# A change to a kernel

A Trainium2 kernel in raw Bass. Each change is traced through the code before it is run; then its result is given, and at the end why.

## The inputs

From the reference program:

~~~python
D_MODEL = 1024
BATCH = 1
SEQ = 256
DEPTH = 2
EPS = 1e-6
PLE_DIM = 256
N_BRANCHES = 4
CONV_CH = 512
CONV_K = 31
SSM_HEADS = 8
SSM_HEAD_DIM = 64
SSM_INNER = SSM_HEADS * SSM_HEAD_DIM
SSM_GROUPS = 2
SSM_STATE = 64
SSM_CONV = 5
SSM_CONV_CH = SSM_INNER + 2 * SSM_GROUPS * SSM_STATE
SSM_CHUNK = 128
ATT_PATTERNS = ((128, 1), (512, 4), (2048, 16))
ATT_GROUPS = len(ATT_PATTERNS)
ATT_HEADS = 8
ATT_HEAD_DIM = 64
ATT_WIDTH = ATT_HEADS * ATT_HEAD_DIM
REL_BUCKETS = 32
REL_MAX_DIST = 1024
FNET_GROUPS = 4
FNET_GROUP_DIM = 128
FNET_WIDTH = FNET_GROUPS * FNET_GROUP_DIM
FFN_DIM = 2816
N_EXPERTS = 8
TOP_K = 2
EXPERT_DIM = 3584
ATT_IN_COLS = 3 * ATT_GROUPS * ATT_WIDTH
CONV_IN_COLS = 2 * CONV_CH
SSM_IN_COLS = SSM_INNER + SSM_CONV_CH + 2 * SSM_HEADS
FNET_IN_COLS = FNET_WIDTH
OFF_CONV = ATT_IN_COLS
OFF_SSM = OFF_CONV + CONV_IN_COLS
OFF_FNET = OFF_SSM + SSM_IN_COLS
IN_COLS = OFF_FNET + FNET_IN_COLS
kernel_name = 'hybrid_parallel_mixer_encoder'
~~~

The reference program's inputs, by name, type and shape:

~~~text
x: float32 [1, 256, 1024]
p: float32 [2, 1, 256, 256]
rel_bias: float32 [32, 24]
norm_mix: float32 [2, 1024]
w_in: float32 [2, 1024, 7440]
conv_dw: float32 [2, 31, 512]
conv_dw_b: float32 [2, 512]
conv_ln_g: float32 [2, 512]
conv_ln_b: float32 [2, 512]
conv_out: float32 [2, 512, 1024]
ssm_conv_w: float32 [2, 5, 768]
ssm_conv_b: float32 [2, 768]
ssm_a_log: float32 [2, 2, 8]
ssm_dt_bias: float32 [2, 2, 8]
ssm_d: float32 [2, 8]
ssm_norm: float32 [2, 512]
ssm_out: float32 [2, 512, 1024]
attn_out: float32 [2, 512, 1024]
fnet_out: float32 [2, 512, 1024]
w_gate: float32 [2, 4, 1024, 1024]
b_gate: float32 [2, 4, 1024]
w_out: float32 [2, 1024, 1024]
norm_ffn: float32 [2, 1024]
ffn_w1: float32 [1, 1024, 2816]
ffn_w3: float32 [1, 1024, 2816]
ffn_w2: float32 [1, 2816, 1024]
moe_router: float32 [1, 1024, 8]
moe_w1: float32 [1, 8, 1024, 3584]
moe_w3: float32 [1, 8, 1024, 3584]
moe_w2: float32 [1, 8, 3584, 1024]
ple_gate: float32 [2, 1024, 1024]
ple_proj: float32 [2, 256, 1024]
final_norm: float32 [1024]
~~~

## The kernel

This version passes the check below. Parts that the changes do not touch are left out, as marked.

~~~python
from contextlib import ExitStack
import math
import numpy as np
import concourse.bass as bass
from concourse import mybir
F32 = mybir.dt.float32
F32R = mybir.dt.float32r
I32 = mybir.dt.int32
U32 = mybir.dt.uint32
ACT = mybir.ActivationFunctionType
ALU = mybir.AluOpType
AX_X = mybir.AxisListType.X
P = 128
D_MODEL = 1024
SEQ = 256
DEPTH = 2
EPS = 1e-6
PLE_DIM = 256
N_BRANCHES = 4
CONV_CH, CONV_K = 512, 31
SSM_HEADS, SSM_HEAD_DIM, SSM_GROUPS, SSM_STATE, SSM_CONV = 8, 64, 2, 64, 5
SSM_INNER = SSM_HEADS * SSM_HEAD_DIM
SSM_CONV_CH = SSM_INNER + 2 * SSM_GROUPS * SSM_STATE
ATT_PATTERNS = ((128, 1), (512, 4), (2048, 16))
ATT_GROUPS, ATT_HEADS, ATT_HEAD_DIM = 3, 8, 64
# ... lines 26 to 31 left out
OFF_SSM = OFF_CONV + 2 * CONV_CH
OFF_DT = OFF_SSM + SSM_INNER + SSM_CONV_CH
OFF_FNET = OFF_DT + 2 * SSM_HEADS
MASKED = -1e30
KT = D_MODEL // P
TT = SEQ // P
CT = CONV_CH // P
XT = SSM_CONV_CH // P
DT = 2 * SSM_HEADS
# ... lines 41 to 45 left out
COLS = BLK // KT
# ... lines 47 to 49 left out
MIX_ROUNDS = 10
DENSE_CHUNKS = FFN_DIM // COLS
EXP_CHUNKS = EXPERT_DIM // COLS
DENSE_ROUNDS = (3 * DENSE_CHUNKS + RING - 1) // RING
PASS_ROUNDS = 3 * EXP_CHUNKS // RING
PLE_BLOCKS = 5
LAYER0_ROUNDS = MIX_ROUNDS + DENSE_ROUNDS + 1
UNIT = BLK // 2
# ... lines 58 to 71 left out
AT = {}
PK = 0
for _name, _n in _PARAMS:
    AT[_name] = PK
# ... lines 76 to 84 left out
FNET, CONV, SSM, ATT = range(4)
BRANCH_OF = (3, 1, 2, 0)
N_PROJ = 59
DTC = 20
SSM_HC = 7
SSM_YC = 6
RC_EXP, RC_MASK = 6, 13
T_XBC, T_Z, T_DT, T_FN, T_V = 8, 14, 18, 19, 23
T_Q = T_V + 12
HB = N_BRANCHES // 2
LATE_BLOCKS = HB * BRANCH_BLOCKS + 4
# ... lines 96 to 101 stand in the diff
    ctx = ExitStack()
    with ctx:
        def sb(name, shape, dt=F32):
            return ctx.enter_context(nc.sbuf_tensor(name, shape, dt))
        def sem(name):
            return ctx.enter_context(nc.semaphore(name))
        scratch = nc.dram_tensor("bias_rows", [ATT_HEADS, ATT_GROUPS, 2 * SEQ], F32)
# ... lines 109 to 113 left out
        mix = sb("mix", [P, KT, SEQ])
        pk = sb("params_sb", [P, PK])
        cst = sb("constants_sb", [P, CK])
        gs = sb("gs", [P, 2, SEQ])
        gt = sb("gt", [P, 2, SEQ])
        xbcp = sb("xbcp", [P, XT, SEQ + 2 * SPAD])
        glu = sb("glu", [P, CT, SEQ + 2 * PAD])
        topi = sb("topi", [P, TT, 8], U32)
        cnt = sb("cnt", [P, 4])
# ... lines 123 to 128 stand in the diff
        glu_a = msb("glu_a", [P, 2, 2, SEQ])
        glu_s = msb("glu_s", [P, 2, 2, SEQ])
        qk = msb("qk", [P, 2 * ATT_GROUPS, HP, SEQ])
        cvfa = msb("cvfa", [P, 2 * CT * SEQ])
        v = msb("v", [P, TT, ATT_GROUPS * ATT_WIDTH])
        ex = msb("ex", [P, 2, 6, P])
        mm_ = msb("mm", [P, 2, 6, P])
        sc = msb("sc", [P, SSM_GROUPS, 6, P])
        ua = msb("ua", [P, 2, 4, P])
        dts = msb("dts", [P, 8, TT * DT])
        dt_ = msb("dt", [P, TT, DT])
# ... lines 140 to 147 left out
        ybr = msb("ybr", [P, N_BRANCHES * CT, SEQ])
# ... lines 149 to 153 left out
        cv = view(cvfa[:, :], 0, [CT, SEQ], "p (c t) -> p c t", c=CT)
        fa = view(cvfa[:, :], CT * SEQ, [2, TT, 2 * P], "p (a t c) -> p a t c", a=2, t=TT)
        cvx = view(glu_a[:, :, :, :], 0, [CT, SEQ], "p (c t) -> p c t", c=CT)
        ys = view(glu_s[:, :, :, :], 0, [TT, SSM_INNER], "p (t c) -> p t c", t=TT)
# ... lines 158 to 160 left out
        xs = view(ybr[:, :, :], 3 * CT * SEQ, [TT, SSM_INNER], "p (t c) -> p t c", t=TT)
        bias = [bias0, view(cvfa[:, :], 0, [TT, GK], "p (t k) -> p t k", t=TT)]
# ... lines 163 to 191 left out
        ps = ctx.enter_context(nc.psum_tensor("ps", [P, 8 * 512], F32))
        def bank(b, lo=0, n=512):
            return ps[:, 512 * b + lo:512 * b + lo + n]
        def par(name, i=0, n=1):
            return pk[:, AT[name] + i:AT[name] + i + n]
        def con(name, i=0, n=P):
            return cst[:, CAT[name] + i:CAT[name] + i + n]
# ... lines 199 to 208 left out
        s_hr = sem("h_tile_ready")
# ... lines 210 to 215 left out
        s_pj = sem("proj_tile_ready")
        s_pf = sem("proj_tile_copied")
        s_glu = sem("glu_ready")
        s_cvw = sem("conv_chain")
# ... lines 220 to 223 left out
        s_lns = sem("ln_sum_ready")
        s_lnc = sem("ln_chain")
# ... lines 226 to 231 left out
        s_xtc = sem("x_transposed_copied")
        s_bc = sem("bc_scores_ready")
        s_sc = sem("bc_scores_masked")
        s_ua = sem("dta_rows_ready")
        s_r = sem("cumsum_ready")
        s_hc = sem("ssm_head_chain")
        s_ex = sem("decay_ready")
        s_mm = sem("ssm_mix_ready")
        s_y = sem("ssm_y_ready")
        s_yh = sem("ssm_head_y_done")
        s_yc = sem("ssm_y_chain")
        s_ya = sem("ssm_sd_ready")
        s_yt = sem("ssm_y_transposed")
        s_ybs = sem("ssm_branch_ready")
# ... lines 246 to 260 left out
        s_sg = sem("gate_ready")
        s_bt = sem("gated_tile")
        s_mz = sem("mix_zeroed")
# ... lines 264 to 302 left out
        s_pg = sem("ple_gate_ready")
        s_pt = sem("ple_term_ready")
        s_out = sem("out_written")
        s_step = sem("pool_step")
        def wait_block(eng, r, j):
            eng.wait_ge(s_loaded[j % RING], (r + (j // RING + 1)) * 16)
# ... lines 309 to 335 left out
        def _(sp):
# ... lines 337 to 339 left out
            sp.dma_start(pk[:, :], pk_in[0]).then_inc(s_pk, 16)
# ... lines 341 to 395 left out
        def _(pe):
            def chain(dst, lhs, rhs):
                for k, (a, b) in enumerate(zip(lhs, rhs)):
                    m = pe.matmul(dst, a, b, start=k == 0, stop=k == len(lhs) - 1)
                return m
# ... lines 401 to 406 left out
            def project(l):
                base = l * N_PROJ
                def room(t):
                    if t >= 4:
                        pe.wait_ge(s_pf, base + (t - 3))
# ... lines 412 to 415 left out
                def product(dst, j, operands, first):
                    for k in range(KT):
                        if first and k % 4 == 0:
                            pe.wait_ge(s_ed, l * (2 * EARLY_BLOCKS) + (2 * j + k // 4 + 1))
# ... lines 420 to 422 left out
                    m.then_inc(s_pj, 1)
# ... lines 424 to 447 left out
                m.then_inc(s_pj, 1)
# ... lines 449 to 451 left out
                    t += 2
                assert t == T_V
                for j in range(11, 17):
# ... lines 455 to 465 stand in the diff
                pe.wait_ge(s_pf, l * N_PROJ + T_Q)
                for g in range(FNET_GROUPS):
                    if g >= 2:
                        pe.wait_ge(s_f1c, l * FNET_GROUPS + (g - 1))
                    for tt in range(TT):
                        m = pe.matmul(bank(4 + g % 2, tt * 2 * P, 2 * P), fu[:, g, tt * P:tt * P + P],
                                      con("dft_ch", 0, 2 * P), start=True, stop=True)
# ... lines 473 to 476 left out
            def fnet_tokens(l, g):
# ... lines 478 to 480 left out
                lhs = [fa[:, g % 2, tt, part * P:part * P + P] for part in range(2) for tt in range(TT)]
                rhs = [con(name, tt * SEQ, SEQ) for name in ("dft_cos", "dft_sin") for tt in range(TT)]
                chain(bank(6 if g % 2 == 0 else 3, 0, SEQ), lhs, rhs).then_inc(s_f2, 1)
            def conv_norm(l, second):
                if second:
# ... lines 486 to 492 stand in the diff
                for tt in range(TT):
                    for c in range(CT):
                        m = pe.transpose(bank(4 + tt, c * P, P), xbc[:, c, tt * P:tt * P + P], con("ident"))
                    m.then_inc(s_xt, 1)
# ... lines 497 to 537 stand in the diff
                r = l * LAYER0_ROUNDS + b
                out_j = PROJ_BLOCKS + 3 * (m_ // 4) + 1
                j = out_j + (1 if m_ % 4 >= 2 else -1)
                if m_ % 2 == 0:
# ... lines 542 to 544 left out
                pe.wait_ge(s_bm, l * (N_BRANCHES * KT) + b * KT + (m_ + 1))
# ... lines 546 to 549 left out
                chain(bank(6 + m_ % 2, SEQ, SEQ), tile_w(j, m_ % 2), [xn[:, k, :] for k in range(KT)]).then_inc(s_br, 1)
            def pair(l, i, half):
                n = l * UNITS + i * 8 + 4 * half
                pe.wait_ge(s_qkp, l * (2 * HP) + i * 4 + (2 * half + 2))
                def scores(u):
                    lo = 64 * (u // TT)
                    if u:
                        pe.wait_ge(s_sb, n + u)
                    for g in range(ATT_GROUPS):
                        m = pe.matmul(bank(4, g * SEQ, SEQ),
                                      qkp[lo:lo + 64, 0, g, (u % TT) * P:(u % TT) * P + P],
                                      qkp[lo:lo + 64, 1, g, :], start=True, stop=True)
# ... lines 562 to 567 stand in the diff
                        m = pe.transpose(bank(2 * (u % 2), b * P, P), sa[:, u % 2, b * P:b * P + P], con("ident"))
                    m.then_inc(s_t, 1)
                def values(u):
                    pe.wait_ge(s_tc, n + (u + 1))
                    chain(bank(2 * (u % 2), GK, 64), [pt[:, u % 2, b * P:b * P + P] for b in range(6)],
                          [v[:, b % 2, bass.ds(i * (2 * P) + (half * P + b // 2 * ATT_WIDTH + 64 * (u // TT)), 64)]
# ... lines 574 to 588 left out
                tile(3)
                transposes(3)
                values(2)
# ... lines 592 to 598 stand in the diff
                        pair(l, i, half)
                pe.wait_ge(s_oc, l * UNITS + UNITS)
                for c in range(CT):
                    for tt in range(TT):
                        m = pe.transpose(bank(c // 2, (c % 2) * SEQ + tt * P, P), ao[:, tt, c * P:c * P + P],
                                         con("ident"))
# ... lines 605 to 611 left out
            def branches(l):
                with pe.Fori(HB, N_BRANCHES) as b:
                    units = l * LATE_UNITS + b * BRANCH_UNITS + (-HB * BRANCH_UNITS)
                    for m_ in range(KT):
                        if m_ >= 4:
                            pe.wait_ge(s_bm, l * (N_BRANCHES * KT) + b * KT + (m_ - 1))
                        else:
                            pe.wait_ge(s_bm, l * (N_BRANCHES * KT) + b * KT + 2)
# ... lines 620 to 637 left out
            def mix_out(l):
                pe.wait_ge(s_bm, (l + 1) * (N_BRANCHES * KT) + 2)
                units = l * LATE_UNITS + HB * BRANCH_UNITS
                for m_ in range(KT):
                    if m_ >= 4:
                        pe.wait_ge(s_hr, l * (2 * KT) + (m_ - 3))
# ... lines 644 to 710 left out
            def experts(passes):
# ... lines 712 to 742 left out
                with pe.Fori(0, n_p) as q:
                    c0 = q * EXP_CHUNKS + DENSE_CHUNKS
                    u0 = q * PASS_UNITS + (DENSE_UNITS + FIRST_UNITS)
                    def step(k, cc, between=None):
# ... lines 747 to 796 left out
            def ple(l, passes):
# ... lines 798 to 801 left out
                for m_ in range(KT):
                    if m_ % 2 == 0:
                        wait_block(pe, r, m_ // 2)
                    if m_ >= 2:
                        pe.wait_ge(s_pt, l * KT + (m_ - 1))
# ... lines 807 to 813 left out
            pe.sem_inc(s_r, 2)
# ... lines 815 to 823 left out
            for j in range(KT):
                norm_sum(0, j)
            with pe.Fori(0, DEPTH) as l:
# ... lines 827 to 836 stand in the diff
                mix_out(l)
                pe.reg_mov(passes, 0)
                with pe.If(l < 1):
# ... lines 840 to 847 left out
        def _(act):
            def squares(ready):
                for j in range(KT):
                    if ready is not None:
                        act.wait_ge(s_hr, ready + (j + 1))
                    act.activation(mix[:, j, :], h[:, j, :], ACT.Square).then_inc(s_sq, 1)
            def norm_root(k):
                act.wait_ge(s_var, k + 1)
                act.activation(rms_t[:, 1, :], rms_t[:, 0, :], ACT.Sqrt).then_inc(s_sd, 1)
            def project(l):
                base = l * N_PROJ
                def tile(t, dst, func=ACT.Copy, rows=(0, SEQ)):
                    act.wait_ge(s_pj, base + (t + 1))
                    act.activation(dst, bank(t % 4, *rows), func).then_inc(s_pf, 1)
                def early_highs(j):
                    if j < EARLY_BLOCKS:
                        if j >= 3:
                            act.wait_ge(s_pj, base + proj_tiles(j - 3))
                        act.wait_ge(s_loaded[j % RING], (l * LAYER0_ROUNDS + (j // RING + 1)) * 16)
                        for u in range(2):
                            act.activation(whi[:, (2 * j + u) % SLOTS, :], ring[:, j % RING, u * UNIT:u * UNIT + UNIT],
                                           ACT.Copy).then_inc(s_eh, 1)
                early_highs(0)
                early_highs(1)
                for k in range(4):
                    act.wait_ge(s_xn, l * (2 * KT) + (2 * k + 2))
                    act.activation((hhi if k < 2 else hlo)[:, k % 2, :, :], xn[:, 2 * k:2 * k + 2, :],
                                   ACT.Copy).then_inc(s_eih, 1)
# ... lines 876 to 905 left out
            def dt_exps(l):
                act.wait_ge(s_dtc, l * DTC + 3)
                act.activation(dts[:, 3, :], dts[:, 2, :], ACT.Exp).then_inc(s_dta, 1)
                act.activation(a_neg[:, :], par("a_log", 0, DT), ACT.Exp).then_inc(s_dta, 1)
            def fnet(l):
                for g in range(FNET_GROUPS):
# ... lines 912 to 914 left out
                    act.activation(fa[:, g % 2, :, :], bank(4 + g % 2).rearrange("p (t c) -> p t c", t=TT),
                                   ACT.Copy).then_inc(s_f1c, 1)
# ... lines 917 to 919 left out
            def fnet_tokens(l, g):
                act.wait_ge(s_f2, l * FNET_GROUPS + (g + 1))
                act.activation(ybr[:, FNET * CT + g, :], bank(6 if g % 2 == 0 else 3, 0, SEQ),
                               ACT.Copy).then_inc(s_f2c, 1)
            def ssm(l):
# ... lines 925 to 961 stand in the diff
                late_inputs(l)
            def gate(l, b, m_, first_bank=6, banks=2):
# ... lines 964 to 971 stand in the diff
                    act.wait_ge(s_am, n + (u + 1))
                    act.activation(sa[:, u % 2, :], sa[:, u % 2, :], ACT.Exp, bias=ast[:, u % 2, 0:1],
                                   accum_out=ast[:, u % 2, 1:2]).then_inc(s_e, 1)
                def copy_t(u):
                    act.wait_ge(s_t, n + (u + 1))
                    act.activation(pt[:, u % 2, :], bank(2 * (u % 2), 0, GK), ACT.Copy).then_inc(s_tc, 1)
# ... lines 978 to 1001 left out
            def late_high(u, r, j):
                act.wait_ge(s_loaded[j % RING], (r + (j // RING + 1)) * 16)
                lo = u % 2 * UNIT
                act.activation(whi[:, u % SLOTS, :], ring[:, j % RING, lo:lo + UNIT], ACT.Copy).then_inc(s_th, 1)
            def late_inputs(l):
                for k in range(4):
                    act.activation(xhi[:, 2 * k:2 * k + 2, :], xn[:, 2 * k:2 * k + 2, :], ACT.Copy).then_inc(s_ih, 1)
# ... lines 1009 to 1012 left out
            def branches(l):
                free_after = (2, 2, 4, 4, 4, 4, 6, 6, 8, 8, 8, 8)
                with act.Fori(HB, N_BRANCHES) as b:
# ... lines 1016 to 1022 left out
                    act.activation(hhi[:, :, :, :].rearrange("p a b t -> p (a b) t"),
                                   ybr[:, bass.ds(b * CT, CT), :], ACT.Copy).then_inc(s_lbh, 1)
# ... lines 1025 to 1030 left out
                act.wait_ge(s_br, (l + 1) * (N_BRANCHES * KT))
                for k in range(4):
                    act.wait_ge(s_bm, l * (N_BRANCHES * KT) + ((N_BRANCHES - 1) * KT + 2 * k + 4))
                    act.activation(xhi[:, 2 * k:2 * k + 2, :], mix[:, 2 * k:2 * k + 2, :], ACT.Copy).then_inc(s_ih, 1)
# ... lines 1035 to 1038 left out
            def high(units, first, u, r, j):
# ... lines 1040 to 1042 left out
                lo = (first + u) % 2 * UNIT
                act.activation(whi[:, slot, :], ring[:, j % RING, lo:lo + UNIT], ACT.Copy).then_inc(s_wh, 1)
# ... lines 1045 to 1047 left out
            def dense():
                for k in range(4):
                    act.wait_ge(s_xn, KT + 2 * k + 2)
                    act.activation(xhi[:, 2 * k:2 * k + 2, :], xn[:, 2 * k:2 * k + 2, :], ACT.Copy).then_inc(s_xh, 1)
                highs(0, 0, 8, MIX_ROUNDS, 0)
                def chunk(c, par_, n, units, r, j, first=False):
# ... lines 1054 to 1061 left out
                    act.activation(hhi[:, par_, :, :], hid[:, :, :], ACT.Copy).then_inc(s_hh, 1)
# ... lines 1063 to 1071 left out
            def route():
                act.wait_ge(s_rc, RC_EXP)
                act.activation(rt[:, :, 1:2], rt[:, :, 0:1], ACT.Exp).then_inc(s_re, 1)
                for j in range(4):
                    act.wait_ge(s_xq, j + 1)
                    tt, half = j // 2, j % 2
                    act.activation(mix[:, tt * 4 + half * 2:tt * 4 + half * 2 + 2, :],
                                   bank(2 * tt + half).rearrange("p (c t) -> p c t", c=2), ACT.Copy).then_inc(s_xqc, 1)
            def experts():
                act.wait_ge(s_rr, 1)
                n_p = act.value_load(passes_sb[0:1, 0:1], min_val=N_EXPERTS, max_val=MAX_PASSES)
                def tokens(n):
                    for j in range(2):
                        act.wait_ge(s_xg, n * 2 + (j + 1))
                        act.activation(xhi[:, 4 * j:4 * j + 4, 0:P], bank(6 + j).rearrange("p (c t) -> p c t", c=4),
                                       ACT.Copy).then_inc(s_xgc, 1)
                def sums(n):
                    act.wait_ge(s_wu, n * PASS_UNITS + (DENSE_UNITS + FIRST_UNITS + SLOTS))
                    act.activation(yx[:, :], ps[:, 4 * 512:6 * 512], ACT.Copy).then_inc(s_edc, 1)
# ... lines 1091 to 1094 left out
                with act.Fori(0, n_p) as q:
# ... lines 1096 to 1098 left out
                    def chunk(k, cc, j, rr):
# ... lines 1100 to 1103 left out
                        if cc == EXP_CHUNKS - 2:
                            act.wait_ge(s_st, q + 1)
                            act.activation(sca[:, :], bank(6, 0, SEQ), ACT.Copy).then_inc(s_stc, 1)
                        act.wait_ge(s_ht, c0 + k + (1 - DENSE_CHUNKS))
                        act.activation(hhi[:, cc % 2, :, 0:P], bank(2 + cc % 2, 0, SEQ).rearrange(
                            "p (h t) -> p h t", h=2), ACT.Copy).then_inc(s_hh, 1)
# ... lines 1110 to 1122 left out
                sums(n_p)
            def ple(l):
                for m_ in range(KT):
# ... lines 1126 to 1132 stand in the diff
            act.wait_ge(s_relT, 1)
            act.activation(rows_sb, ps[0:ATT_HEADS, 0:3 * 512].rearrange("p (g c) -> p g c", g=3),
                           ACT.Copy).then_inc(s_relC, 1)
            act.wait_ge(s_relC, 1)
            act.dma_start(scratch.ap(), rows_sb).then_inc(s_relW, 16)
            with act.Fori(0, DEPTH) as l:
# ... lines 1139 to 1146 stand in the diff
                norm_root(l * 2 + 1)
                with act.If(l < 1):
                    dense()
# ... lines 1150 to 1154 left out
                with act.If(l < DEPTH - 1):
                    act.dma_start(pk[:, :], pk_in[DEPTH - 1]).then_inc(s_pk, 16)
            norm_root(2 * DEPTH)
        @block.vector
        def _(dve):
            def gain(k, j):
                return cst[:, bass.ds(k * KT + (CAT["gains"] + j), 1)]
            def norm(k):
                dve.wait_ge(s_ms, k + 1)
                dve.tensor_scalar(rms_t[:, 0, :], bank(7, 0, SEQ), 1.0 / D_MODEL, EPS, ALU.mult,
                                  ALU.add).then_inc(s_var, 1)
                dve.wait_ge(s_sd, k + 1)
                dve.reciprocal(rstd[:, :], rms_t[:, 1, :]).then_inc(s_rs, 1)
# ... lines 1168 to 1171 left out
            def early_low(l, j):
                for u in range(2):
                    dve.wait_ge(s_eh, l * (2 * EARLY_BLOCKS) + (2 * j + u + 1))
# ... lines 1175 to 1177 left out
            def glu_pair(l, pair):
                dve.wait_ge(s_pf, l * N_PROJ + (4 * pair + 4))
# ... lines 1180 to 1195 left out
            def conv(l, first, last):
                n = l * (CT * CONV_K)
                for op in range(first, last):
                    tap, c = divmod(op, CT)
                    if tap < 2:
                        dve.wait_ge(s_glu, l * 2 + 2)
                    col = par("conv_dw", op)
                    if tap == 0:
                        i = dve.tensor_scalar(cv[:, c, :], glu[:, c, 0:SEQ], col, par("conv_b", c), ALU.mult, ALU.add)
                    else:
                        dve.wait_ge(s_cvw, n + (op - CT + 1))
                        i = dve.scalar_tensor_tensor(out=cv[:, c, :], in0=glu[:, c, tap:tap + SEQ], scalar=col,
                                                     in1=cv[:, c, :], op0=ALU.mult, op1=ALU.add)
                    i.then_inc(s_cvw, 1)
            def ssm_conv(l, first, last):
                n = l * (XT * SSM_CONV)
                for c in range(first, last):
                    dve.wait_ge(s_pf, l * N_PROJ + (T_XBC + c + 1))
# ... lines 1214 to 1222 left out
            def time_steps(l):
                dve.wait_ge(s_pf, l * N_PROJ + (T_DT + 1))
# ... lines 1225 to 1254 left out
                link(dve.scalar_tensor_tensor(out=dt_flat, in0=dts[:, 1, :], scalar=2.0, in1=dts[:, 2, :],
                                              op0=ALU.mult, op1=ALU.add))
                dve.wait_ge(s_dta, l * 2 + 2)
                for tt in range(TT):
                    i = dve.scalar_tensor_tensor(out=dta[:, tt, :], in0=dt_[:, tt, :], scalar=-1.0, in1=a_neg[:, :],
                                                 op0=ALU.mult, op1=ALU.mult)
# ... lines 1261 to 1276 stand in the diff
                dve.wait_ge(s_lnc, l * 5 + 4)
                for c in range(CT):
                    i = dve.tensor_tensor(cvx[:, c, :], cvx[:, c, :], rstd[:, :], ALU.mult)
                i.then_inc(s_lnc, 1)
            def ssm_scores(l):
                for g in range(SSM_GROUPS):
                    dve.wait_ge(s_bc, l * 2 + (g + 1))
                    src = bank(6 + g)
                    dve.tensor_tensor(sc[:, g, 0, :], src[:, 0:P], con("upto"), ALU.mult)
                    dve.tensor_copy(sc[:, g, 1, :], src[:, P:2 * P])
                    dve.tensor_tensor(sc[:, g, 2, :], src[:, 3 * P:4 * P], con("upto"), ALU.mult)
                    dve.tensor_tensor(sc[:, g, 3, :], src[:, 0:P], con("from"), ALU.mult)
# ... lines 1289 to 1297 stand in the diff
                        dve.wait_ge(s_r, n + (g + 3))
                        for part in range(4):
                            dve.tensor_tensor_reduce(dg[:, part, :], bank(g, part * P, P), con("ident"), -1.0, 0.0, ALU.mult,
                                                     ALU.add, nb[:, g, part:part + 1]).then_inc(s_hc, 1)
                        dve.wait_ge(s_hc, c0 + 4)
                        dve.tensor_tensor(nb[:, g, 4:5], bank(g, P - 1, 1), nb[:, g, 0:1], ALU.add).then_inc(s_hc, 1)
                        dve.tensor_tensor(nb[:, g, 5:6], bank(g, 3 * P, 1), nb[:, g, 3:4], ALU.add).then_inc(s_hc, 1)
                        dve.wait_ge(s_hc, c0 + 6)
                        for b, (row, col) in enumerate(((0, 0), (1, 4), (1, 1), (2, 2), (2, 5), (3, 3))):
# ... lines 1307 to 1332 stand in the diff
                dve.wait_ge(s_yh, l * SSM_HEADS + SSM_HEADS)
                dve.tensor_tensor(ys[:, :, :], ys[:, :, :], z[:, :, :], ALU.mult).then_inc(s_yc, 1)
                dve.wait_ge(s_yc, c0 + 1)
                for tt in range(TT):
                    if tt:
                        dve.wait_ge(s_yc, c0 + 1 + tt)
                    dve.tensor_tensor_reduce(ysq[:, :], ys[:, tt, :], ys[:, tt, :], 1.0, 0.0, ALU.mult, ALU.add,
                                             yst[:, tt:tt + 1]).then_inc(s_yc, 1)
                dve.wait_ge(s_yc, c0 + 3)
                dve.tensor_scalar(yst[:, 2:4], yst[:, 0:2], 1.0 / SSM_INNER, EPS, ALU.mult, ALU.add).then_inc(s_yc, 1)
                dve.wait_ge(s_ya, l + 1)
                dve.reciprocal(yst[:, 6:8], yst[:, 4:6]).then_inc(s_yc, 1)
                dve.wait_ge(s_yc, c0 + 5)
                for tt in range(TT):
                    i = dve.tensor_scalar(ys[:, tt, :], ys[:, tt, :], yst[:, 6 + tt:7 + tt], None, ALU.mult)
                i.then_inc(s_yc, 1)
# ... lines 1349 to 1355 stand in the diff
                n = l * UNITS + i * 8 + 4 * half
                def biased(u):
                    dve.wait_ge(s_s, n + (u + 2))
                    if u % TT == 0:
                        dve.wait_ge(s_bia[u // TT], (l * HP + i * 2 + (half + 1)) * (16 * TT))
                    if u >= 2:
                        dve.wait_ge(s_t, n + (u - 1))
                    dve.scalar_tensor_tensor(out=sa[:, u % 2, :], in0=bank(4, 0, GK),
                                             scalar=float(ATT_HEAD_DIM) ** -0.5, in1=bias[u // TT][:, u % TT, :],
                                             op0=ALU.mult, op1=ALU.add).then_inc(s_sb, 1)
# ... lines 1366 to 1391 left out
                inverse(2)
                tile(3)
                scaled(2)
# ... lines 1395 to 1401 stand in the diff
                        pair(l, i, half)
            def late_low(units, u, j):
                dve.wait_ge(s_th, units + (u + 1))
                lo = u % 2 * UNIT
                dve.tensor_tensor(wlo[:, u % SLOTS, :], ring[:, j % RING, lo:lo + UNIT], whi[:, u % SLOTS, :],
# ... lines 1407 to 1412 left out
            def branches(l):
# ... lines 1414 to 1431 left out
                dve.wait_ge(s_bm, (l + 1) * (N_BRANCHES * KT) + 2)
                input_low(l, 4, mix)
                for u in range(2, 8):
                    late_low(l * LATE_UNITS + HB * BRANCH_UNITS, u, PROJ_BLOCKS + u // 2)
# ... lines 1436 to 1442 stand in the diff
                lo = (first + u) % 2 * UNIT
                dve.tensor_tensor(wlo[:, slot, :], ring[:, j % RING, lo:lo + UNIT], whi[:, slot, :],
                                  ALU.subtract).then_inc(s_wl, 1)
# ... lines 1446 to 1525 left out
            def experts():
# ... lines 1527 to 1540 left out
                def add(n, m_):
# ... lines 1542 to 1544 left out
                    dve.tensor_tensor(h[:, m_, :], h[:, m_, :], bank(6 + m_ % 2, 0, SEQ), ALU.add).then_inc(s_ea, 1)
# ... lines 1546 to 1576 left out
                for m_ in range(KT):
                    add(n_p, m_)
                dve.memset(cnt[:, 3:4], 0.0).then_inc(s_h, 1)
            def ple(l):
# ... lines 1581 to 1591 stand in the diff
            dve.wait_ge(s_cst, 16)
# ... lines 1593 to 1598 stand in the diff
                early_low(l, 8)
                conv(l, 8, 16)
                for j in range(3):
# ... lines 1602 to 1604 left out
                conv(l, 16, 24)
                early_low(l, 13)
                time_steps(l)
# ... lines 1608 to 1615 stand in the diff
                attention(l)
                branches(l)
                mix_out(l)
# ... lines 1619 to 1627 left out
        def _(pool):
# ... lines 1629 to 1642 left out
            with pool.Fori(0, DEPTH) as l:
# ... lines 1644 to 1646 left out
                pool.wait_ge(s_pj, l * N_PROJ + T_Q)
                pool.sem_inc(s_step, 1)
                with pool.Fori(0, SSM_HEADS // SSM_GROUPS) as hh:
                    pool.wait_ge(s_dtc, l * DTC + DTC)
                    n = l * SSM_HEADS + hh * 2
                    for g in range(SSM_GROUPS):
                        pool.wait_ge(s_r, n + (g + 1))
                        for d in range(2):
                            for tt in range(TT):
                                col = dta[:, tt, bass.ds(hh + (d * SSM_HEADS + g * 4), 1)]
                                k = pool.tensor_tensor(ua[:, g, 2 * d + tt, :], con("upto" if d == 0 else "from"),
                                                       col.to_broadcast([P, P]), ALU.mult)
                        k.then_inc(s_ua, 1)
                pool.wait_ge(s_lns, l * 2 + 2)
# ... lines 1661 to 1670 stand in the diff
                        pool.tensor_copy(dst[:, :, :, ::-1] if which == 0 else dst, src).then_inc(s_qkp, 1)
                    with pool.If(i < HP - 1):
                        for slot in range(2):
# ... lines 1674 to 1688 left out
def _expert_blocks(w1, w3, w2):
    parts = [_swiglu_blocks(*w) for w in zip(w1, w3, w2)]
# ... lines 1691 to 1693 left out
def _mixer_blocks(w_in, w_gate, branch_out, w_out):
    c = OFF_CONV
    conv = [_cols(w_in, c + o, c + o + COLS) for o in (0, CONV_CH, COLS, CONV_CH + COLS)]
    xbc = OFF_SSM + SSM_INNER
    parts = conv + [_cols(w_in, xbc, OFF_DT), _cols(w_in, OFF_SSM, xbc),
# ... lines 1699 to 1709 left out
def _constants():
# ... lines 1711 to 1717 left out
    parts = {"ident": np.eye(P), "upto": t[:, None] <= t[None], "from": t[:, None] >= t[None],
             "before": t[:, None] < t[None], "ones": np.ones((P, P)), "slots": np.tile(t, (P, 1)),
# ... lines 1720 to 1735 left out
def kernel(x, p, rel_bias, norm_mix, w_in, conv_dw, conv_dw_b, conv_ln_g, conv_ln_b, conv_out, ssm_conv_w,
# ... lines 1737 to 1751 left out
    def params(l):
        parts = {
# ... lines 1754 to 1784 left out
~~~

## The check

Each version is built for the chip and then run in the instruction-level simulator with its race detector on. The run must end, and the outputs must be finite and agree with the reference within bounds. A version can fail by a data race, a semaphore race, a deadlock, NaN or inf, wrong values, a read of memory that it has not written, or a refusal by the build. The simulator fills memory that was never written with NaN and refuses most reads of bytes that still belong to an earlier tile.

## Change 1, to the kernel above

~~~diff
--- before.py
+++ after.py
@@ -96,6 +96,7 @@
 EARLY_BLOCKS = 17
 BRANCH_UNITS, LATE_UNITS = 2 * BRANCH_BLOCKS, 2 * LATE_BLOCKS
 UNITS = ATT_HEADS * TT
+CONV_LATE = CT * CONV_K - 28
 HP = ATT_HEADS // 2
 GK = ATT_GROUPS * SEQ
 def trunk_program(nc, x, wm, wd, we, wp, pk_in, cst_in, onehot, relb, out):
@@ -123,6 +124,7 @@
         passes_sb = sb("passes", [P, 1], I32)
         rstd = sb("rstd", [P, SEQ])
         rms_t = sb("rms_t", [P, 2, SEQ])
+        half_b = sb("half_b_gate", [P, N_BRANCHES * KT])
         mixers = ExitStack()
         def msb(name, shape, dt=F32):
             return mixers.enter_context(nc.sbuf_tensor(name, shape, dt))
@@ -455,11 +457,16 @@
                     token_major(j, t)
                     t += 2
                 assert t == T_Q
-            def query_key(l, i, t):
+            def query_key(l, t):
                 j = 17 + t // 2
                 if t % 2 == 0:
-                    wait_block(pe, l * LAYER0_ROUNDS + i, j)
-                pe.wait_ge(s_pf, l * N_PROJ + i * 12 + (T_Q + t - 3))
+                    wait_block(pe, l * LAYER0_ROUNDS, j)
+                if t < 2:
+                    pe.wait_ge(s_xtc, l * TT + (t + 1))
+                elif t < 4:
+                    pe.wait_ge(s_sc, l * 2 + (t - 1))
+                else:
+                    pe.wait_ge(s_pf, l * N_PROJ + (T_Q + t - 3))
                 chain(bank(4 + t % 4, 0, SEQ), tile_w(j, t % 2),
                       [xn[:, k, :] for k in range(KT)]).then_inc(s_pj, 1)
             def fnet(l):
@@ -486,7 +493,7 @@
                     pe.wait_ge(s_lnc, l * 5 + 2)
                 else:
                     pe.wait_ge(s_cvw, l * (CT * CONV_K) + CT * CONV_K)
-                chain(bank(7, second * SEQ, SEQ), [con("ones")] * CT, [cv[:, t, :] for t in range(CT)]).then_inc(s_lns, 1)
+                chain(bank(2 + second, SEQ, SEQ), [con("ones")] * CT, [cv[:, t, :] for t in range(CT)]).then_inc(s_lns, 1)
             def x_token_major(l):
                 pe.wait_ge(s_xa, l * XT + XT)
                 pe.wait_ge(s_f1c, l * FNET_GROUPS + FNET_GROUPS)
@@ -497,41 +504,42 @@
             def ssm_prep(l):
                 pe.wait_ge(s_f2c, l * FNET_GROUPS + FNET_GROUPS)
                 for g in range(SSM_GROUPS):
-                    if g == 1:
-                        pe.wait_ge(s_lnc, l * 5 + 3)
                     lo = g * SSM_STATE
                     for tt in range(TT):
                         m = pe.matmul(bank(6 + g, tt * SEQ, SEQ), xbc[lo:lo + SSM_STATE, CT, tt * P:tt * P + P],
                                       xbc[lo:lo + SSM_STATE, CT + 1, :], start=True, stop=True)
                     m.then_inc(s_bc, 1)
-            def ssm_heads(l):
-                with pe.Fori(0, 2) as i:
-                    pe.wait_ge(s_pf, l * N_PROJ + T_Q)
-                    pe.wait_ge(s_xtc, l * TT + TT)
-                    pe.wait_ge(s_sc, l * 2 + 2)
-                    for step in range(2):
-                        n = l * SSM_HEADS + i * 4 + 2 * step
-                        for g in range(SSM_GROUPS):
-                            pe.wait_ge(s_ua, n + (g + 1))
-                            for part in range(4):
-                                m = pe.matmul(bank(g, part * P, P), con("ones"), ua[:, g, part, :], start=True, stop=True)
-                            m.then_inc(s_r, 1)
-                        for t in range(4):
-                            query_key(l, i, 4 * step + t)
-                        for g in range(SSM_GROUPS):
-                            pe.wait_ge(s_mm, n + (g + 1))
-                            for tt, parts in enumerate((((0, 0), (3, 0), (4, 1)), ((1, 0), (2, 1), (5, 1)))):
-                                m = chain(bank(2 + g, tt * 64, 64), [mm_[:, g, b, :] for b, _ in parts],
-                                          [xs[:, s, bass.ds(i * P + (step * 64 + g * 256), 64)] for _, s in parts])
-                            m.then_inc(s_y, 1)
-                    for t in range(8, 12):
-                        query_key(l, i, t)
+            def cumsums(l, hh):
+                for g in range(SSM_GROUPS):
+                    pe.wait_ge(s_ua, l * SSM_HEADS + (2 * hh + g + 1))
+                    for part in range(4):
+                        m = pe.matmul(bank(g, part * P, P), con("ones"), ua[:, g, part, :], start=True, stop=True)
+                    m.then_inc(s_r, 1)
+            def head_y(l, hh):
+                for g in range(SSM_GROUPS):
+                    pe.wait_ge(s_mm, l * SSM_HEADS + (2 * hh + g + 1))
+                    for tt, parts in enumerate((((0, 0), (3, 0), (4, 1)), ((1, 0), (2, 1), (5, 1)))):
+                        lo = hh * 64 + g * 256
+                        m = chain(bank(2 + g, tt * 64, 64), [mm_[:, g, b, :] for b, _ in parts],
+                                  [xs[:, s, lo:lo + 64] for _, s in parts])
+                    m.then_inc(s_y, 1)
+            def query_key_heads(l):
+                cumsums(l, 0)
+                for hh in range(SSM_HEADS // SSM_GROUPS):
+                    for t in range(5):
+                        query_key(l, 5 * hh + t)
+                        if hh >= 2 and t == 2:
+                            conv_norm(l, hh - 2)
+                    head_y(l, hh)
+                    if hh < SSM_HEADS // SSM_GROUPS - 1:
+                        cumsums(l, hh + 1)
+                for t in range(20, 24):
+                    query_key(l, t)
             def ssm_out(l):
                 pe.wait_ge(s_yc, l * SSM_YC + SSM_YC)
-                pe.wait_ge(s_pf, l * N_PROJ + N_PROJ)
                 for c in range(CT):
                     for tt in range(TT):
-                        m = pe.transpose(bank(4 + c // 2, (c % 2) * SEQ + tt * P, P), ys[:, tt, c * P:c * P + P],
+                        m = pe.transpose(bank(c // 2, (c % 2) * SEQ + tt * P, P), ys[:, tt, c * P:c * P + P],
                                          con("ident"))
                 m.then_inc(s_yt, 1)
             def branch_tile(l, b, m_):
@@ -562,6 +570,8 @@
                     m.then_inc(s_s, 1)
                 def transposes(u):
                     pe.wait_ge(s_e, n + (u + 1))
+                    if u == 0:
+                        pe.wait_ge(s_ybs, l + 1)
                     if u >= 2:
                         pe.wait_ge(s_oc, n + (u - 1))
                     for b in range(2 * ATT_GROUPS):
@@ -592,7 +602,7 @@
                 values(3)
             def attention(l):
                 with pe.Fori(0, HB) as i:
-                    pe.wait_ge(s_ybs, l + 1)
+                    pe.wait_ge(s_pf, l * N_PROJ + N_PROJ)
                     pe.wait_ge(s_yc, l * SSM_YC + 1)
                     pe.wait_ge(s_lna, l * (CT + 1) + (CT + 1))
                     for half in range(2):
@@ -827,10 +837,8 @@
                 project(l)
                 fnet(l)
                 x_token_major(l)
-                conv_norm(l, 0)
-                conv_norm(l, 1)
                 ssm_prep(l)
-                ssm_heads(l)
+                query_key_heads(l)
                 ssm_out(l)
                 attention(l)
                 branches(l)
@@ -925,37 +933,43 @@
                 for c in range(XT):
                     act.wait_ge(s_xc, l * (XT * SSM_CONV) + (c + 1) * SSM_CONV)
                     act.activation(xbc[:, c, :], xbc[:, c, :], ACT.Silu).then_inc(s_xa, 1)
-            def conv_norm(l):
+            def conv_root(l):
                 act.wait_ge(s_lnc, l * 5 + 3)
                 act.activation(rms_t[:, 1, :], rms_t[:, 0, :], ACT.Sqrt).then_inc(s_lna, 1)
+            def conv_silu(l):
                 act.wait_ge(s_lnc, l * 5 + 5)
                 for c in range(CT):
                     act.activation(ybr[:, CONV * CT + c, :], cvx[:, c, :], ACT.Silu, bias=par("ln_b", c),
                                    scale=par("ln_g", c)).then_inc(s_lna, 1)
-            def ssm_heads(l):
+            def query_key(l, t):
+                act.wait_ge(s_pj, l * N_PROJ + (T_Q + t + 1))
+                act.activation(qk[:, t // HP, t % HP, :], bank(4 + t % 4, 0, SEQ), ACT.Copy).then_inc(s_pf, 1)
+            def decay(l, hh, g):
+                n = l * SSM_HEADS + 2 * hh + g
+                act.wait_ge(s_hc, n * SSM_HC + SSM_HC)
+                act.activation(ex[:, g, :, :], ex[:, g, :, :], ACT.Exp).then_inc(s_ex, 1)
+            def query_key_heads(l):
                 for tt in range(TT):
                     act.wait_ge(s_xt, l * TT + (tt + 1))
                     act.activation(xs[:, tt, :], bank(4 + tt), ACT.Copy).then_inc(s_xtc, 1)
-                with act.Fori(0, 2) as i:
-                    def query_key(t):
-                        act.wait_ge(s_pj, l * N_PROJ + i * 12 + (T_Q + t + 1))
-                        act.activation(qk[:, bass.ds(i * ATT_GROUPS + t // HP, 1), t % HP, :], bank(4 + t % 4, 0, SEQ),
-                                       ACT.Copy).then_inc(s_pf, 1)
-                    for step in range(2):
-                        n = l * SSM_HEADS + i * 4 + 2 * step
-                        for g in range(SSM_GROUPS):
-                            query_key(4 * step + g)
-                            act.wait_ge(s_hc, (n + g) * SSM_HC + SSM_HC)
-                            act.activation(ex[:, g, :, :], ex[:, g, :, :], ACT.Exp).then_inc(s_ex, 1)
-                        query_key(4 * step + 2)
-                        query_key(4 * step + 3)
-                    for t in range(8, 12):
-                        query_key(t)
+                for hh in range(SSM_HEADS // SSM_GROUPS):
+                    decay(l, hh, 0)
+                    query_key(l, 5 * hh)
+                    decay(l, hh, 1)
+                    for t in range(1, 4):
+                        query_key(l, 5 * hh + t)
+                    if hh == 3:
+                        conv_root(l)
+                    query_key(l, 5 * hh + 4)
+                conv_silu(l)
+                query_key(l, 20)
                 act.wait_ge(s_yc, l * SSM_YC + 4)
                 act.activation(yst[:, 4:6], yst[:, 2:4], ACT.Sqrt).then_inc(s_ya, 1)
+                for t in range(21, 24):
+                    query_key(l, t)
                 act.wait_ge(s_yt, l + 1)
                 for c in range(CT):
-                    m = act.activation(ybr[:, SSM * CT + c, :], bank(4 + c // 2, (c % 2) * SEQ, SEQ), ACT.Copy,
+                    m = act.activation(ybr[:, SSM * CT + c, :], bank(c // 2, (c % 2) * SEQ, SEQ), ACT.Copy,
                                        scale=par("ssm_norm", c))
                 m.then_inc(s_ybs, 1)
                 act.wait_ge(s_lna, l * (CT + 1) + (CT + 1))
@@ -964,8 +978,8 @@
                 n = l * (N_BRANCHES * KT) + b * KT
                 act.wait_ge(s_br, n + (m_ + 1))
                 act.wait_ge(s_bm, n + (m_ + 1))
-                act.activation(gs[:, m_ % 2, :], bank(first_bank + m_ % banks, SEQ, SEQ), ACT.Sigmoid,
-                               bias=pk[:, bass.ds(b * KT + (AT["b_gate"] + m_), 1)]).then_inc(s_sg, 1)
+                act.activation(gs[:, m_ % 2, :], bank(first_bank + m_ % banks, SEQ, SEQ), ACT.Tanh,
+                               bias=half_b[:, bass.ds(b * KT + m_, 1)], scale=0.5).then_inc(s_sg, 1)
             def pair(l, i, half):
                 n = l * UNITS + i * 8 + 4 * half
                 def probs(u):
@@ -1126,7 +1140,8 @@
                     act.wait_ge(s_pl, l * KT + (KT + m_ + 1))
                     if m_ >= 2:
                         act.wait_ge(s_pt, l * KT + (m_ - 1))
-                    act.activation(gs[:, m_ % 2, :], bank(2 * (m_ % 2) + 1, 0, SEQ), ACT.Sigmoid).then_inc(s_pg, 1)
+                    act.activation(gs[:, m_ % 2, :], bank(2 * (m_ % 2) + 1, 0, SEQ), ACT.Tanh,
+                                   scale=0.5).then_inc(s_pg, 1)
             act.dma_start(relb_sb, relb).then_inc(s_relL, 16)
             act.wait_ge(s_x, 16)
             squares(None)
@@ -1139,8 +1154,7 @@
                 norm_root(l * 2)
                 project(l)
                 fnet(l)
-                conv_norm(l)
-                ssm_heads(l)
+                query_key_heads(l)
                 attention(l)
                 branches(l)
                 squares(l * (2 * KT))
@@ -1261,16 +1275,17 @@
                     i.then_inc(s_dtc, 1)
                     done += 1
                 assert done == DTC, done
-            def conv_norm(l):
+            def conv_center(l):
                 dve.wait_ge(s_lns, l * 2 + 1)
                 for c in range(CT):
-                    i = dve.scalar_tensor_tensor(out=cvx[:, c, :], in0=bank(7, 0, SEQ), scalar=-1.0 / CONV_CH,
+                    i = dve.scalar_tensor_tensor(out=cvx[:, c, :], in0=bank(2, SEQ, SEQ), scalar=-1.0 / CONV_CH,
                                                  in1=cv[:, c, :], op0=ALU.mult, op1=ALU.add)
                 i.then_inc(s_lnc, 1)
                 dve.wait_ge(s_lnc, l * 5 + 1)
                 dve.tensor_tensor(cv[:, :, :], cvx[:, :, :], cvx[:, :, :], ALU.mult).then_inc(s_lnc, 1)
+            def conv_scale(l):
                 dve.wait_ge(s_lns, l * 2 + 2)
-                dve.tensor_scalar(rms_t[:, 0, :], bank(7, SEQ, SEQ), 1.0 / CONV_CH, EPS, ALU.mult,
+                dve.tensor_scalar(rms_t[:, 0, :], bank(3, SEQ, SEQ), 1.0 / CONV_CH, EPS, ALU.mult,
                                   ALU.add).then_inc(s_lnc, 1)
                 dve.wait_ge(s_lna, l * (CT + 1) + 1)
                 dve.reciprocal(rstd[:, :], rms_t[:, 1, :]).then_inc(s_lnc, 1)
@@ -1289,9 +1304,9 @@
                     dve.tensor_copy(sc[:, g, 4, :], src[:, 2 * P:3 * P])
                     dve.tensor_tensor(sc[:, g, 5, :], src[:, 3 * P:4 * P], con("from"), ALU.mult).then_inc(s_sc, 1)
             def ssm_heads(l):
-                with dve.Fori(0, SSM_HEADS // SSM_GROUPS) as hh:
-                    dve.wait_ge(s_sc, l * 2 + 2)
-                    dve.wait_ge(s_xtc, l * TT + TT)
+                dve.wait_ge(s_sc, l * 2 + 2)
+                dve.wait_ge(s_xtc, l * TT + TT)
+                for hh in range(SSM_HEADS // SSM_GROUPS):
                     n = l * SSM_HEADS + hh * 2
                     for g in range(SSM_GROUPS):
                         c0 = (n + g) * SSM_HC
@@ -1307,26 +1322,31 @@
                             i = dve.tensor_scalar(ex[:, g, b, :], bank(g, row * P, P), nb[:, g, col:col + 1], 0.0,
                                                   ALU.add, ALU.min)
                         i.then_inc(s_hc, 1)
-                        if g == 1:
-                            head_mix(l, hh, n, 0)
+                    head_mix(l, hh, n, 0)
                     head_mix(l, hh, n, 1)
+                    if hh < 2:
+                        conv(l, CONV_LATE + 14 * hh, CONV_LATE + 14 * hh + 14)
+                    elif hh == 2:
+                        conv_center(l)
+                    else:
+                        conv_scale(l)
                     for g in range(SSM_GROUPS):
                         head_y(l, hh, n, g)
             def head_mix(l, hh, n, g):
                 dve.wait_ge(s_ex, n + (g + 1))
                 for lo, hi, tt, d in ((0, 2, 0, 0), (2, 3, 1, 0), (3, 4, 0, 1), (4, 6, 1, 1)):
                     i = dve.scalar_tensor_tensor(out=mm_[:, g, lo:hi, :], in0=ex[:, g, lo:hi, :],
-                                                 scalar=dt_[:, tt, bass.ds(hh + (d * SSM_HEADS + g * 4), 1)],
+                                                 scalar=dt_[:, tt, hh + d * SSM_HEADS + g * 4:hh + d * SSM_HEADS + g * 4 + 1],
                                                  in1=sc[:, g, lo:hi, :], op0=ALU.mult, op1=ALU.mult)
                 i.then_inc(s_mm, 1)
                 dve.wait_ge(s_mm, n + (g + 1))
             def head_y(l, hh, n, g):
                 dve.wait_ge(s_y, n + (g + 1))
+                lo, head = hh * 64 + g * 256, hh + g * 4
                 for tt in range(TT):
-                    i = dve.scalar_tensor_tensor(out=ys[:, tt, bass.ds(hh * 64 + g * 256, 64)],
-                                                 in0=xs[:, tt, bass.ds(hh * 64 + g * 256, 64)],
-                                                 scalar=pk[:, bass.ds(hh + (AT["ssm_d"] + g * 4), 1)],
-                                                 in1=bank(2 + g, tt * 64, 64), op0=ALU.mult, op1=ALU.add)
+                    i = dve.scalar_tensor_tensor(out=ys[:, tt, lo:lo + 64], in0=xs[:, tt, lo:lo + 64],
+                                                 scalar=par("ssm_d", head), in1=bank(2 + g, tt * 64, 64),
+                                                 op0=ALU.mult, op1=ALU.add)
                 i.then_inc(s_yh, 1)
             def ssm_out(l):
                 c0 = l * SSM_YC
@@ -1349,7 +1369,9 @@
             def gated(l, b, m_, first_bank=6, banks=2):
                 n = l * (N_BRANCHES * KT) + b * KT
                 dve.wait_ge(s_sg, n + (m_ + 1))
-                dve.tensor_tensor(gt[:, m_ % 2, :], gs[:, m_ % 2, :], bank(first_bank + m_ % banks, 0, SEQ), ALU.mult).then_inc(s_bt, 1)
+                dve.scalar_tensor_tensor(out=gt[:, m_ % 2, :], in0=gs[:, m_ % 2, :], scalar=1.0,
+                                         in1=bank(first_bank + m_ % banks, 0, SEQ), op0=ALU.add,
+                                         op1=ALU.mult).then_inc(s_bt, 1)
                 dve.wait_ge(s_bt, n + (m_ + 1))
                 dve.tensor_tensor(mix[:, m_, :], mix[:, m_, :], gt[:, m_ % 2, :], ALU.add).then_inc(s_bm, 1)
             def pair(l, i, half):
@@ -1395,7 +1417,6 @@
                 inverse(3)
                 scaled(3)
             def attention(l):
-                dve.memset(mix[:, :, :], 0.0).then_inc(s_mz, 1)
                 with dve.Fori(0, HB) as i:
                     dve.wait_ge(s_mz, l + 1)
                     for half in range(2):
@@ -1436,7 +1457,8 @@
             def mix_out(l):
                 for m_ in range(KT):
                     dve.wait_ge(s_wo, l * KT + (m_ + 1))
-                    dve.tensor_tensor(h[:, m_, :], h[:, m_, :], bank(m_ % 4, 0, SEQ), ALU.add).then_inc(s_hr, 1)
+                    dve.scalar_tensor_tensor(out=h[:, m_, :], in0=bank(m_ % 4, 0, SEQ), scalar=0.5, in1=h[:, m_, :],
+                                             op0=ALU.mult, op1=ALU.add).then_inc(s_hr, 1)
             def low(units, first, u, r, j):
                 slot = (first + u) % SLOTS
                 dve.wait_ge(s_wh, units + (u + 1))
@@ -1581,11 +1603,12 @@
                 dve.wait_ge(s_h, l + 1)
                 for m_ in range(KT):
                     dve.wait_ge(s_pg, l * KT + (m_ + 1))
-                    dve.tensor_tensor(mix[:, m_, :], gs[:, m_ % 2, :], bank(2 * (m_ % 2), 0, SEQ),
-                                      ALU.mult).then_inc(s_pt, 1)
+                    dve.scalar_tensor_tensor(out=mix[:, m_, :], in0=gs[:, m_ % 2, :], scalar=1.0,
+                                             in1=bank(2 * (m_ % 2), 0, SEQ), op0=ALU.add, op1=ALU.mult).then_inc(s_pt, 1)
                 dve.wait_ge(s_pt, l * KT + KT)
                 for m_ in range(KT):
-                    dve.tensor_tensor(h[:, m_, :], h[:, m_, :], mix[:, m_, :], ALU.add).then_inc(s_hr, 1)
+                    dve.scalar_tensor_tensor(out=h[:, m_, :], in0=mix[:, m_, :], scalar=0.5, in1=h[:, m_, :],
+                                             op0=ALU.mult, op1=ALU.add).then_inc(s_hr, 1)
             dve.sem_inc(s_bm, 2)
             dve.sem_inc(s_ea, 2)
             dve.wait_ge(s_zero, 2)
@@ -1593,6 +1616,7 @@
             with dve.Fori(0, DEPTH) as l:
                 norm(l * 2)
                 dve.wait_ge(s_pk, l * 16 + 16)
+                dve.tensor_scalar(half_b[:, :], par("b_gate", 0, N_BRANCHES * KT), 0.5, None, ALU.mult)
                 early(l)
                 early_low(l, 7)
                 conv(l, 0, 8)
@@ -1608,8 +1632,8 @@
                 for j in range(14, EARLY_BLOCKS):
                     early_low(l, j)
                     conv(l, 8 * j - 88, 8 * j - 80)
-                conv(l, 8 * EARLY_BLOCKS - 88, CT * CONV_K)
-                conv_norm(l)
+                dve.memset(mix[:, :, :], 0.0).then_inc(s_mz, 1)
+                conv(l, 8 * EARLY_BLOCKS - 88, CONV_LATE)
                 ssm_scores(l)
                 ssm_heads(l)
                 ssm_out(l)
@@ -1661,10 +1685,10 @@
                 pool.sem_inc(s_step, 1)
                 load_bias(l, 0, 1)
                 with pool.Fori(0, HP) as i:
-                    pool.wait_ge(s_pf, l * N_PROJ + N_PROJ)
+                    pool.wait_ge(s_pf, l * N_PROJ + i + (T_Q + 21))
                     n = l * UNITS + i * 4
                     pool.wait_ge(s_s, n + 1)
-                    pool.wait_ge(s_yc, l * SSM_YC + 1)
+                    pool.wait_ge(s_mm, l * SSM_HEADS + SSM_HEADS)
                     for which in range(2):
                         src = qk[:, which * ATT_GROUPS:(which + 1) * ATT_GROUPS, bass.ds(i, 1), :]
                         dst = qkp[:, which, :, :].rearrange("p g (o t) -> p g o t", o=1)
~~~

### Trace

1. Hunks in order.
- `CONV_LATE` = 4·31 − 28 = 96.
- New `half_b` [P, 32], 128 bytes a partition.
- PE `query_key`: t = 0..23, waits on `s_xtc`, `s_sc`, `s_pf`; banks 4..7.
- PE `conv_norm`: sums move from bank 7 to columns 256..511 of banks 2 and 3.
- PE `ssm_prep` drops `s_lnc`; `cumsums`, `head_y`, `query_key_heads` unrolled; `ssm_out` moves to banks 0, 1 and drops `s_pf`.
- PE `transposes(0)` takes the `s_ybs` wait; the `attention` head waits `s_pf` ≥ `N_PROJ`.
- PE main order follows.
- ACT: `conv_root`, `conv_silu`, `query_key`, `decay` interleaved; SSM copy from banks 0, 1.
- ACT `gate` and `ple`: Tanh, scale 0.5, in `gate` with bias `half_b`; main order follows.
- DVE `conv_center`, `conv_scale` read banks 2, 3.
- DVE `ssm_heads` unrolled, with conv ops 96..123.
- DVE `gated`, `mix_out`, `ple`: (1 + tanh) with a factor 0.5.
- The `mix` memset moves ahead of the last early `conv`; `half_b` is written after `s_pk`.
- Pool: `s_pf` ≥ i + T_Q + 21, `s_mm` ≥ 8 in place of `s_yc`.

2. Arithmetic. sigmoid(x + b) = 0.5·(1 + tanh(0.5x + 0.5b)). The Trainium skill, ScalarE: Activation LUTs, gives out = func(scale·in + bias), so `half_b` = 0.5·b is right. `gated` leaves `mix` doubled, and `mix_out` halves the linear projection; `ple` halves likewise. Conv ops: 48..95, 96..109, 110..123, giving `s_cvw` = 124. Each new DVE op has one PSUM input.

3. Deadlock, l = 0, T_Q = 35. At hh = 0 PE runs `cumsums(0)`, t = 0..4, `head_y(0)`. t = 4 needs `s_pf` ≥ 36, ACT's copy of t = 0, behind `decay(0,0)`, which needs `s_hc` ≥ 7; DVE needs `s_r` ≥ 3, given by the initial 2 plus `cumsums(0)`. At hh = 2 PE `conv_norm(0)` needs `s_cvw` 124, which DVE finishes in its hh = 1. At hh = 3 `conv_norm(1)` needs `s_lnc` ≥ 2 from `conv_center`, done in DVE hh = 2. `conv_scale` waits `s_lna` ≥ 1; `conv_root` follows the copy of t = 18, which PE issues needing `s_pf` ≥ 50 only. Pool waits `s_lns` ≥ 2 after all `ua` rows. No cycle forms.

4. Banks 4..7 under `query_key`. t = 0, 1 wait `s_xtc` ≥ 1, 2 (ACT's reads of banks 4, 5); t = 2, 3 wait `s_sc` ≥ 1, 2, raised by the last `ssm_scores` op; t ≥ 4 waits for the copy of t − 4. `ssm_prep` no longer needs `s_lnc`, since bank 7 holds no conv sums.

5. Banks 0, 1. `cumsums(0)` lost `s_pf` ≥ T_Q, but PE `fnet` holds `pe.wait_ge(s_pf, l * N_PROJ + T_Q)` earlier. `cumsums(hh+1)` follows `head_y(hh)`, whose `s_mm` wait lies behind DVE's reads through `s_hc` and `s_ex`. `ssm_out` waits `s_yc` ≥ 6; `transposes(0)` waits `s_ybs`. Covered.

6. Banks 2, 3: does a PE write meet a DVE read of the same bank? Values at l = 0.
- PE `head_y(hh)` writes columns 0..127 after `s_mm` ≥ 2hh + g + 1. DVE raises that in hh, after its `head_y(hh−1)` reads.
- hh = 2: PE `conv_norm(0)` writes bank 2 after t = 12, whose `s_pf` ≥ 44 is the copy of t = 8, after `decay(1,1)`. Its own wait `s_cvw` ≥ 124 is raised by op 123, which DVE issues before its `head_y(1)`. So DVE's read `in1=bank(2 + g, tt * 64, 64)` for hh = 1, g = 0 comes after the increment PE waits on. Is there another order? t = 10 waits `s_pf` ≥ 42, t = 11 ≥ 43, t = 12 ≥ 44: copies of t = 6, 7, 8, all ahead of `decay(2,0)`. `cumsums(2)` waits `s_ua` ≥ 5, 6, from Pool, which waits `s_r` ≥ 5, 6, raised by PE's `cumsums(1)`. None passes through DVE's `head_y(1)`. The write to columns 256..511 and the read of columns 0..127 are unordered, and both are released by op 123.
- hh = 2 again: DVE `conv_center` reads `bank(2, SEQ, SEQ)` right after `head_mix(2,1)`. PE `head_y(2)` writes bank 2, columns 0..127, on `s_mm` ≥ 5, raised before those reads, and waits on no `s_lnc`.
- hh = 3: `conv_norm(1)` writes bank 3 on `s_lnc` ≥ 2, raised before DVE's `head_y(2)` reads bank 3; its earlier wait `s_pf` ≥ 49 (t = 13) precedes `decay(3,0)`. Unordered. `conv_scale` reads bank 3 after `head_mix(3,1)`, while PE `head_y(3)` may write bank 3 on `s_mm` ≥ 8.
The columns are disjoint, but all accesses span 128 partitions. The Trainium skill, PSUM — Partial Sum Buffer, states that two engines on one bank × quadrant collide even at disjoint columns, and that guards go by bank. Four unguarded pairs stand. The written-bits do no harm: PE runs the chains one after another, each begun with `start`, and `start` clears bits, not data.

7. `half_b`. DVE writes it without an increment, but later DVE increments (`s_mm`, `s_hc`) reach ACT long before `gate`. Layer 1's rewrite follows `norm(2)`, behind `s_sd` from ACT, after the gates. The read of `pk` follows `s_pk`.

8. `mix` memset. `mix` held squares, read by PE `norm_sum` before `s_ms`, which `norm` waits on. Whether left-out views alias `mix` during the early phase is not shown.

9. SBUF aliases. `conv` now writes `cv` later; `fa` occupies the other half of `cvfa`. `bias[1]` overlays `cv`, and Pool loads it after `s_lns` ≥ 2, when PE has read the squares. `ys` overlays `glu_s`, not `glu`, so the late conv ops read intact data. `xs` sits in `ybr` slot 3, `conv_silu` writes slot 1. `rstd` is rewritten in `conv_scale` after t ≤ 17 only, but PE reads `xn`, not `rstd`.

10. Pool. The copy for i needs t = i, 4+i, …, 20+i; `s_pf` ≥ 35 + 21 + i covers t = 20 + i. `qkp` is defined in left-out lines, so whether `s_mm` ≥ 8 frees its bytes cannot be settled. Scores into banks 4, 5 follow `s_pf` ≥ 59.

11. Weighing. No refusal, cycle or wrong arithmetic shows. The missing orders on banks 2 and 3 are structural on every schedule; the first met is `conv_norm(0)` writing bank 2 against DVE's `head_y(1)` read, both released by conv op 123. A pass needs these disjoint-column accesses never to be counted as a conflict. The forecast is a data race by PSUM bank conflict.

Verdict before the run: it fails with a data race (chance of passing: 27 in 100).

### Result

The version failed with a data race.

~~~text
PsumBankConflict: PSUM bank conflict (core 0): PE WRITE(ps) and the earlier DVE READ(ps) both use PSUM bank 2, partitions 0-31, and nothing orders them: the earlier instruction is DVE instruction #324 and engine PE is only synchronized with DVE instructions through #322.
Prior Instruction I-8121 : DVE TensorScalarPtr out=[dt.float32@glu_s_set+576:[[1024, 128], [1, 64]]] in=[dt.float32@ybr_set+3648:[[4096, 128], [1, 64]], dt.float32@params_sb_set+209:[[952, 128], [1, 1]], dt.float32@ps_set+1088:[[4096, 128], [1, 64]]] op0=AluOpType.mult reverse0=False op1=AluOpType.add reverse1=False apply_transpose=False is_tensor_scalar_addr=False is_scalar_tensor_tensor=True is_tensor_tensor_scan=False negate_second_output=False  update:S[ssm_head_y_done]++1
Current Instruction I-2257 :  PE Matmult wait:S[conv_chain]>=R[PE_tmp_2254] out=[dt.float32@ps_set+1280:[[4096, 128], [1, 256]]] in=[dt.float32@cvfa_set:[[2048, 128], [1, 256]], dt.float32@constants_sb_set+512:[[2096, 128], [1, 128]]] start_tensor_calc=True stop_tensor_calc=False tile_size=(128, 128) tile_position=(0, 0) 
~~~

## Why change 1 failed

Another version passed the same check. Against the failing version:

~~~diff
--- before.py
+++ after.py
@@ -493,7 +493,7 @@
                     pe.wait_ge(s_lnc, l * 5 + 2)
                 else:
                     pe.wait_ge(s_cvw, l * (CT * CONV_K) + CT * CONV_K)
-                chain(bank(2 + second, SEQ, SEQ), [con("ones")] * CT, [cv[:, t, :] for t in range(CT)]).then_inc(s_lns, 1)
+                chain(bank(3, 0, SEQ), [con("ones")] * CT, [cv[:, t, :] for t in range(CT)]).then_inc(s_lns, 1)
             def x_token_major(l):
                 pe.wait_ge(s_xa, l * XT + XT)
                 pe.wait_ge(s_f1c, l * FNET_GROUPS + FNET_GROUPS)
@@ -520,7 +520,7 @@
                     pe.wait_ge(s_mm, l * SSM_HEADS + (2 * hh + g + 1))
                     for tt, parts in enumerate((((0, 0), (3, 0), (4, 1)), ((1, 0), (2, 1), (5, 1)))):
                         lo = hh * 64 + g * 256
-                        m = chain(bank(2 + g, tt * 64, 64), [mm_[:, g, b, :] for b, _ in parts],
+                        m = chain(bank(2, g * P + tt * 64, 64), [mm_[:, g, b, :] for b, _ in parts],
                                   [xs[:, s, lo:lo + 64] for _, s in parts])
                     m.then_inc(s_y, 1)
             def query_key_heads(l):
@@ -1278,14 +1278,14 @@
             def conv_center(l):
                 dve.wait_ge(s_lns, l * 2 + 1)
                 for c in range(CT):
-                    i = dve.scalar_tensor_tensor(out=cvx[:, c, :], in0=bank(2, SEQ, SEQ), scalar=-1.0 / CONV_CH,
+                    i = dve.scalar_tensor_tensor(out=cvx[:, c, :], in0=bank(3, 0, SEQ), scalar=-1.0 / CONV_CH,
                                                  in1=cv[:, c, :], op0=ALU.mult, op1=ALU.add)
                 i.then_inc(s_lnc, 1)
                 dve.wait_ge(s_lnc, l * 5 + 1)
                 dve.tensor_tensor(cv[:, :, :], cvx[:, :, :], cvx[:, :, :], ALU.mult).then_inc(s_lnc, 1)
             def conv_scale(l):
                 dve.wait_ge(s_lns, l * 2 + 2)
-                dve.tensor_scalar(rms_t[:, 0, :], bank(3, SEQ, SEQ), 1.0 / CONV_CH, EPS, ALU.mult,
+                dve.tensor_scalar(rms_t[:, 0, :], bank(3, 0, SEQ), 1.0 / CONV_CH, EPS, ALU.mult,
                                   ALU.add).then_inc(s_lnc, 1)
                 dve.wait_ge(s_lna, l * (CT + 1) + 1)
                 dve.reciprocal(rstd[:, :], rms_t[:, 1, :]).then_inc(s_lnc, 1)
@@ -1341,11 +1341,11 @@
                 i.then_inc(s_mm, 1)
                 dve.wait_ge(s_mm, n + (g + 1))
             def head_y(l, hh, n, g):
-                dve.wait_ge(s_y, n + (g + 1))
+                dve.wait_ge(s_y, n + 2)
                 lo, head = hh * 64 + g * 256, hh + g * 4
                 for tt in range(TT):
                     i = dve.scalar_tensor_tensor(out=ys[:, tt, lo:lo + 64], in0=xs[:, tt, lo:lo + 64],
-                                                 scalar=par("ssm_d", head), in1=bank(2 + g, tt * 64, 64),
+                                                 scalar=par("ssm_d", head), in1=bank(2, g * P + tt * 64, 64),
                                                  op0=ALU.mult, op1=ALU.add)
                 i.then_inc(s_yh, 1)
             def ssm_out(l):
~~~

After the change, PE `conv_norm` writes `bank(2 + second, SEQ, SEQ)`, in the banks DVE `head_y` reads through `bank(2 + g, tt * 64, 64)`. I-2257 writes offset 1280 = bank 2, column 256, the first sum. I-8121 reads 1088 = bank 2, column 64, and writes `ys` at 576 = 512 + 64, so hh = 1, g = 0, tt = 1. PE's wait `s_cvw` ≥ 124 is met by conv op 123 (likely #322), which DVE issues before `head_y(1)`. No PE wait covers these reads.

The rule is in the Trainium skill, PSUM — Partial Sum Buffer: two engines on one bank × quadrant collide even at disjoint columns. The message agrees. A chip would raise `PSUM_COLLISION` and could return wrong data whenever the two overlap.

In the original kernel the sums sat in bank 7, and `s_y` and `s_mm` ordered the `head_y` accesses to banks 2 and 3.

The repair is a cure. Both sums go to `bank(3, 0, SEQ)`, where the `s_lnc` wait of the second follows `conv_center`'s reads. Both groups go to `bank(2, g * P + tt * 64, 64)`, and `dve.wait_ge(s_y, n + 2)` holds the reads until both are written.

The trace in hindsight. Step 6 decided it, naming the reported pair. Its three further pairs were not run separately; the passing version has none, since the sums and `head_y` no longer share a bank.

False steps:
- Step 2, "Each new DVE op has one PSUM input": the `half_b` write, the memset and `ple`'s `h` update have none.
- Step 3, "needing `s_pf` ≥ 50 only": t = 18 also passes `wait_block` and follows `conv_norm(1)`'s `s_lnc` ≥ 2.
- Step 9, "after t ≤ 17 only": `conv_root` follows the copy of t = 18.

Steps 8 and 10 left aliases open, and step 9 assumed what the unprinted `load_bias` loads. Those lines pass unchanged in the repaired version, in the simulator only.

To carry over. When a change moves a matmul output into free columns of a PSUM bank that another engine reads, find for each write of the bank, moved or not, and each of that engine's reads of it a wait that orders the two: the write behind an increment that comes after the read, or the read behind an increment that comes after the write. Disjoint columns of one bank × quadrant give no protection.
